# A change to a kernel

A Trainium2 kernel in raw Bass. Each change is traced through the code before it is run; then its result is given, and at the end why.

## The inputs

From the reference program:

~~~python
D_MODEL = 1024
BATCH = 1
SEQ = 256
DEPTH = 4
N_MIXERS = 3
N_A_LAYERS = (DEPTH + 2) // 3
N_B_LAYERS = (DEPTH + 1) // 3
N_C_LAYERS = DEPTH // 3
RMS_EPS = 1e-6
A_EXPAND = 128
A_HEADS = D_MODEL // A_EXPAND
A_HEAD_V = D_MODEL // A_HEADS
A_CHUNK = 64
B_HEAD_DIM = 128
B_HEADS = D_MODEL // B_HEAD_DIM
B_BLOCK = 256
B_TOPK = 3
B_QUERY_BLOCK = 128
REL_BUCKETS = 32
REL_MAX_DISTANCE = 1024
C_WINDOWS = (2, 4, 8, 16)
C_GROUPS = len(C_WINDOWS)
C_GROUP_DIM = D_MODEL // C_GROUPS
D_FF = 4 * D_MODEL
kernel_name = "hybrid_hgrn2_moba_pool_decoder"
_drawn_inputs = setup_inputs
def setup_inputs(seed: int = 0) -> dict:
    key = jax.random.key(seed)
    ks = jax.random.split(key, 16)
    def nrm(k, shape, fan_in):
        return jax.random.normal(k, shape, jnp.float32) * (fan_in ** -0.5)
    def gain(k, shape, s=0.05):
        return 1.0 + s * jax.random.normal(k, shape, jnp.float32)
    return {
        'x': jax.random.normal(ks[0], (BATCH, SEQ, D_MODEL), jnp.float32),
        'norm_mix': gain(ks[1], (DEPTH, D_MODEL)),
        'norm_mlp': gain(ks[2], (DEPTH, D_MODEL)),
        'norm_final': gain(ks[3], (D_MODEL,)),
        'a_w_in': nrm(ks[4], (N_A_LAYERS, D_MODEL, 4 * D_MODEL), D_MODEL),
        'a_lower_bound': jax.random.normal(ks[5], (N_A_LAYERS, A_HEADS * A_EXPAND), jnp.float32),
        'a_head_norm': gain(ks[6], (N_A_LAYERS, A_HEAD_V)),
        'a_w_out': nrm(ks[7], (N_A_LAYERS, D_MODEL, D_MODEL), D_MODEL),
        'b_w_qkv': nrm(ks[8], (N_B_LAYERS, D_MODEL, 3 * D_MODEL), D_MODEL),
        'b_w_out': nrm(ks[9], (N_B_LAYERS, D_MODEL, D_MODEL), D_MODEL),
        'rel_bias': 0.3 * jax.random.normal(ks[10], (REL_BUCKETS, B_HEADS), jnp.float32),
        'c_w_group': nrm(ks[11], (N_C_LAYERS, C_GROUPS, C_GROUP_DIM, C_GROUP_DIM), C_GROUP_DIM),
        'c_scale': gain(ks[12], (N_C_LAYERS, D_MODEL), 0.1),
        'mlp_w1': nrm(ks[13], (DEPTH, D_MODEL, D_FF), D_MODEL),
        'mlp_w2': nrm(ks[14], (DEPTH, D_FF, D_MODEL), D_FF),
    }
def setup_inputs(seed=0):
    import zlib
    import numpy as np
    out = dict(_drawn_inputs(seed))
    spreads = {}
    factors = {'a_lower_bound': 3.053}
    for name, (base, spread) in spreads.items():
        noise = np.random.default_rng([zlib.crc32(name.encode()), seed]).standard_normal(out[name].shape)
        drawn = base * np.exp(spread * noise) if base else spread * noise
        out[name] = __import__('jax').numpy.asarray(drawn.astype(out[name].dtype))
    for name, factor in factors.items():
        out[name] = (out[name] * factor).astype(out[name].dtype)
    return out
~~~

## The kernel

This version passes the check below. Parts that the changes do not touch are left out, as marked.

~~~python
from contextlib import ExitStack
import numpy as np
import concourse.bass as bass
from concourse import mybir
P = 128
ALU = mybir.AluOpType
ACT = mybir.ActivationFunctionType
AX = mybir.AxisListType
F32 = mybir.dt.float32
F32R = mybir.dt.float32r
U8 = mybir.dt.uint8
SEQ, D, DFF, DEPTH, HEADS, BUCKETS = 256, 1024, 4096, 4, 8, 32
KT = D // P
# ... lines 14 to 71 left out
def build_decoder(nc, x, norm_mix, norm_mlp, norm_final, a_w_in, a_lower_bound, a_head_norm, a_w_out,
# ... lines 73 to 81 left out
    for layer in range(DEPTH):
# ... lines 83 to 96 left out
    for layer in range(DEPTH):
# ... lines 98 to 104 left out
    with ctx:
        def sb(name, shape, dt=F32):
            return ctx.enter_context(nc.sbuf_tensor(name, shape, dt))
        def sem(name):
            return ctx.enter_context(nc.semaphore(name))
        raw = sb("raw", [P, 2, 2, 2048])
        whi = sb("whi", [P, 2, 2, 2048], F32R)
        wlo = sb("wlo", [P, 2, 2, 2048], F32R)
        xT = sb("xT", [P, KT, SEQ])
        hn = sb("hn", [P, KT, SEQ])
        xhl = sb("xhl", [P, KT, 2, SEQ], F32R)
        xh, xl = xhl[:, :, 0, :], xhl[:, :, 1, :]
        rstd = sb("rstd", [P, SEQ])
        ident = sb("ident", [P, P])
        ones = sb("ones", [P, P])
# ... lines 120 to 155 left out
        hn_flat = hn[:, :, :].rearrange("p a b -> p (a b)")
# ... lines 157 to 183 left out
        x_gained = carve(4096, KT, SEQ)
# ... lines 185 to 187 left out
        hb_pair = ctx.enter_context(nc.psum_tensor("hb", [P, 2, 512], F32))
        hb = [hb_pair[:, i, :] for i in range(2)]
        acc = [ctx.enter_context(nc.psum_tensor(f"acc{i}", [P, 512], F32)) for i in range(4)]
        misc_pair = ctx.enter_context(nc.psum_tensor("misc", [P, 2, 512], F32))
        misc = [misc_pair[:, i, :] for i in range(2)]
        bias_dram = nc.dram_tensor("bias_rows", [HEADS, 2 * SEQ], F32, kind="Internal").ap()
        raw_in = [[sem(f"raw_in{p}{u}") for u in range(2)] for p in range(2)]
        hi_done, lo_done, down_done = sem("hi_done"), sem("lo_done"), sem("down_done")
        bank_ready, bank_free = sem("bank_ready"), sem("bank_free")
        acc_ready, y_sb, back_mm = sem("acc_ready"), sem("y_sb"), sem("back_mm")
        x_ready, sq_ready, sum_ready, ms_mm = sem("x_ready"), sem("sq_ready"), sem("sum_ready"), sem("ms_mm")
        rstd_ready, hn_done = sem("rstd_ready"), sem("hn_done")
# ... lines 200 to 225 left out
        def w_k(t, g, kt, lo, hi):
            return t[:, g % 2, kt // 4, kt % 4 * CH + lo:kt % 4 * CH + hi]
# ... lines 228 to 231 left out
        def gain_col(n, f):
            if n == 2 * DEPTH:
# ... lines 234 to 237 left out
        def used(g):
            for layer in range(DEPTH):
# ... lines 240 to 246 left out
                    elif name != "mlp":
                        found = bank_ready, b + 2 * k + 2, 0
                    elif k == 2 * NCH - 1:
                        found = acc_ready, 4 * (layer + 1), 0
                    elif k > 1 and k % 2 == 0:
                        found = down_done, (NCH - 1) * layer + k // 2, 2
                    else:
                        found = bank_ready, b + 2 * (k if k < 2 else (k + 1) // 2) + 2, 4
            return found
        def o_count(layer):
# ... lines 257 to 264 stand in the diff
            return acc[3] if n % 2 else misc[0]
        after_quarter = [(0,), (1,), (2, 3), (4,), (5,), (6, 7), (8,), (9,), (10, 11), (12,), (13,), (14, 15), (), (), (), ()]
        def wait_level_taken(eng, j, level):
            quad, at = divmod(level, 8)
            if at == 7:
                eng.wait_ge(cross_sb, 2 * j + quad + 1)
            else:
                eng.wait_ge(g_read, 14 * j + 7 * quad + at + 1)
        @block.sync
        def _(sp):
            sp.dma_start(x_tok, x[0].rearrange("(t p) d -> p t d", p=P)).then_inc(x_in, 16)
            sp.dma_start(gain_rows[0:32, :], norm_mix.rearrange("l (f p) -> (l f) p", p=P)).then_inc(const_in, 16)
            sp.dma_start(gain_rows[32:64, :], norm_mlp.rearrange("l (f p) -> (l f) p", p=P)).then_inc(const_in, 16)
# ... lines 278 to 280 left out
            def load(g, src=None):
                for u in range(2):
                    if g >= 2:
                        sp.wait_ge(lo_done, 2 * (g - 2) + u + 1)
# ... lines 285 to 293 left out
            for layer in range(DEPTH):
# ... lines 295 to 314 left out
                with sp.Fori(0, (NCH - 2) // 2) as it:
                    for c in range(4):
                        g = g0 + 3 + c
                        for u in range(2):
# ... lines 319 to 324 left out
                            sp.wait_ge(lo_done, 8 * it + (2 * (g - 2) + u + 1))
# ... lines 326 to 341 left out
        def _(pe):
            def ones_mm(n):
# ... lines 344 to 346 left out
                for i in range(2):
                    mm = pe.matmul(ms_bank(n)[:, 0:SEQ], ones[:, :], hn[:, i, :], start=i == 0, stop=i == 1)
                mm.then_inc(ms_mm, 1)
            def token_column(n):
                pe.wait_ge(rstd_ready, n + 1)
                for t in range(TT):
                    mm = pe.transpose(misc[1][:, t * P:(t + 1) * P], rstd[:, t * P:(t + 1) * P], ident[:, :])
# ... lines 354 to 367 left out
            def need_weights(g, u):
                pe.wait_ge(lo_done, 2 * g + u + 1)
            def need_x(n, f):
                if (n, f) not in seen:
                    seen.add((n, f))
                    pe.wait_ge(xl_done, 8 * n + f + 1)
# ... lines 374 to 378 left out
            def t_block(g, bank, half, fcol, need, k0=0, k1=KT, x_=(xh, xl)):
                o = bank[:, half * SEQ:(half + 1) * SEQ]
                for kt in range(k0, k1):
# ... lines 382 to 384 left out
                    h, l = (w_k(t, g, kt, fcol * P, (fcol + 1) * P) for t in (whi, wlo))
                    pe.matmul(o, h, x_[0][:, kt, :], start=kt == 0 and half == 0, stop=False,
                              skip_group_check=True)
                    pe.matmul(o, h, x_[1][:, kt, :], start=False, stop=False, skip_group_check=True)
                    mm = pe.matmul(o, l, x_[0][:, kt, :], start=False, stop=kt == KT - 1,
                                   skip_group_check=True)
                return mm
            def w_half(g, bank, t, k0, k1, need):
                for kt in range(k0, k1):
# ... lines 394 to 396 left out
                    h, l = (w_k(x_, g, kt, 0, CH) for x_ in (whi, wlo))
                    xs, ls = xh[:, kt, t * P:(t + 1) * P], xl[:, kt, t * P:(t + 1) * P]
                    pe.matmul(bank[:, :], xs, h, start=kt == 0, stop=False)
                    pe.matmul(bank[:, :], xs, l, start=False, stop=False)
                    mm = pe.matmul(bank[:, :], ls, h, start=False, stop=kt == KT - 1)
                return mm
            def group(kind, g, k, last_read, need, between=lambda: None, banks=hb, x_=(xh, xl),
                      early=False):
                if early:
                    for q in range(2):
                        for i in range(2):
# ... lines 408 to 416 left out
                            between()
                    return
                for i in range(2):
                    last_read(k + i)
                    for q in range(2):
                        if kind == "T":
                            mm = t_block(g, banks[i], q, 2 * i + q, need, 0, KT, x_)
                        else:
                            mm = w_half(g, banks[i], i, 4 * q, 4 * q + 4, need)
                        if q:
# ... lines 427 to 456 stand in the diff
                    for t in range(TT):
                        o = acc[2 * c + t][:, :]
                        for kt in range(4):
                            if c == 0 and t == 0 and kt % 2 == 0:
                                pe.wait_ge(lo_done, lo_at + (kt // 2 + 1))
                                pe.wait_ge(hl_done, hl_at + (kt // 2 + 1))
                            at = kt % 2 * D + c * CH
                            h, l = (w[:, g % 2, kt // 2, at:at + CH] for w in (whi, wlo))
                            ys, yl = (y[:, par, kt, t * P:(t + 1) * P] for y in (hh, hl))
                            pe.matmul(o, ys, h, start=first and kt == 0, stop=False, skip_group_check=True)
                            pe.matmul(o, ys, l, start=False, stop=False, skip_group_check=True)
                            mm = pe.matmul(o, yl, h, start=False, stop=last and kt == 3, skip_group_check=True)
# ... lines 469 to 474 left out
            def back_transposes(layer, c):
                pe.wait_ge(y_sb, 4 * layer + 2 * c + 2)
                for k in (2 * c, 2 * c + 1):
                    for f in (2 * k, 2 * k + 1):
                        for t in range(TT):
                            at = (f % 2 * TT + t) * P
                            mm = pe.transpose(out_banks[k][:, at:at + P], y_tok[:, 2 * c + t, f % 4 * P:(f % 4 + 1) * P],
# ... lines 482 to 485 left out
            pe.transpose(misc[1][:, 0:82], gain_rows, ident[0:82, 0:82]).then_inc(gains_T, 1)
            pe.wait_ge(x_in, 16)
            for f in range(KT):
# ... lines 489 to 502 left out
            for layer in range(DEPTH):
                n = mix_norm(layer)
                g0, b0 = first_group[f"in{layer}"], first_bank[f"in{layer}"]
                need = lambda kt, n=n: need_x(n, kt)
                j = layer // 3
                if layer % 3 == 0:
# ... lines 509 to 514 left out
                    group("W", g0, 0, acc_read, need, norm_steps(n), acc[0:2], early=True)
                    group("W", g0 + 1, 2, lambda k: None, need, banks=acc[2:4])
                    def k_transposes(c):
# ... lines 518 to 522 left out
                        for h in range(2):
                            for t in range(TT):
                                mm = pe.transpose(misc[c % 2][:, (h * TT + t) * P:(h * TT + t + 1) * P],
# ... lines 526 to 552 left out
                    def diagonal_products(quad):
# ... lines 554 to 557 left out
                        for tile in range(TT):
                            gb = acc[tile] if quad else misc[tile]
# ... lines 560 to 563 left out
                    def quad_outputs(quad):
                        pe.wait_ge(part_done, 2 * j + quad + 1)
                        pe.wait_ge(cross_sb, 2 * j + quad + 1)
                        pe.wait_ge(bank_free, free_count(layer) + 8)
                        for p in (2 * quad, 2 * quad + 1):
                            for i in range(2):
                                h = 2 * p + i
                                o = o_banks[p][:, i * SEQ:(i + 1) * SEQ]
                                v0, v1 = (v[:, t, h * P:(h + 1) * P] for t in range(TT))
                                pe.matmul(o, v0, att[:, h % 4, 0:2, :], start=True, stop=False, skip_group_check=True)
                                mm = pe.matmul(o[:, P:SEQ], v1, att[:, h % 4, 2, :], start=False, stop=True,
                                               skip_group_check=True)
                            mm.then_inc(o_mm, 1)
                    def oms_step(p):
                        pe.wait_ge(osq_done, 4 * j + p + 1)
                        if p < 2:
                            pe.wait_ge(diag_read, 4 * j + 3 + p)
                        else:
                            pe.wait_ge(ors_done, 4 * j + p - 1)
                        pe.matmul(ms_banks[p][:, :], ones[:, :], o_r_at[p], start=True, stop=True)\
                            .then_inc(oms_mm, 1)
# ... lines 585 to 598 left out
                    if layer == 0:
                        e_step(0)
                        e_step(1)
                    group("T", g0 + 3, 6, free, need, q_steps)
                    if layer == 3:
                        e_step(2)
                        e_step(3)
                    k_transposes(2)
                    k_transposes(3)
                    pe.wait_ge(silu_done, 8 * j + 2)
# ... lines 609 to 615 stand in the diff
                        if quarters[0] in also:
                            also[quarters[0]]()
                        quarters[0] += 1
                    for c, kind in enumerate("WWTT"):
                        group(kind, g0 + 4 + c, 8 + 2 * c, free, need, some_steps)
                    go = first_group[f"out{layer}"]
                    def out_half(k, half):
                        for q in range(2):
                            f = 2 * k + q
                            mm = t_block(go + f // 4, out_banks[k], q, f % 4, need_out, 4 * half, 4 * half + 4, (oh, ol))
                        return mm
                    asked = set()
                    def need_out(kt):
# ... lines 629 to 639 stand in the diff
                        out_half(k, 1).then_inc(bank_ready, 1)
                elif layer % 3 == 1:
                    pe.wait_ge(tab_in, 32)
                    pe.wait_ge(pool_const, 6)
                    pe.wait_ge(y_sb, 4 * (layer - 1) + 3)
                    pe.matmul(acc[2][0:HEADS, :], tab[:, :], bucket, start=True, stop=True).then_inc(bias_row_mm, 1)
                    def s_step(h):
                        s = acc[h % 2]
                        pe.wait_ge(bank_free, free_count(layer) + 4 * (h // 4 + 1))
                        if h == 0:
# ... lines 650 to 656 left out
                        pe.matmul(s[:, P:2 * P], ident_r[:, :], bh[:, h, 0:P], start=True, stop=False,
                                  skip_group_check=True)
                        pe.matmul(s[:, P:2 * P], ident_r[:, :], bl[:, h, 0:P], start=False, stop=False,
                                  skip_group_check=True)
                        pe.matmul(s[:, 2 * P:3 * P], ident_r[:, :], bh[:, h, own], start=False, stop=False,
                                  skip_group_check=True)
                        pe.matmul(s[:, 2 * P:3 * P], ident_r[:, :], bl[:, h, own], start=False, stop=False,
                                  skip_group_check=True)
                        mm = pe.matmul(s[:, P:3 * P], qT[:, h, P:SEQ], kT[:, h, :], start=False, stop=True,
                                       skip_group_check=True)
# ... lines 667 to 675 left out
                    quarter = [0]
                    def some_steps():
                        h, odd = divmod(quarter[0], 2)
# ... lines 679 to 682 left out
                        quarter[0] += 1
# ... lines 684 to 688 left out
                    for c in range(6):
                        group("TTTTWW"[c], g0 + c, 2 * c, bank_wait, need,
                              some_steps if c else norm_steps(n, some_steps), hb if c else acc[0:2], early=c == 0)
                    while quarter[0] < 2 * (HEADS + 5):
# ... lines 693 to 697 left out
                if layer % 3 == 1:
# ... lines 699 to 705 left out
                    for c in range(2):
                        group("T", go + c, 2 * c, lambda k: None, need_o_once, banks=out_banks[2 * c:2 * c + 2],
                              x_=(oh, ol))
                elif layer % 3 == 2:
                    for c in range(2):
                        for t in range(TT):
# ... lines 712 to 715 left out
                            for i in range(2):
                                o = acc[2 * c + t][:, i * SEQ:(i + 1) * SEQ]
                                need_weights(g0, c)
                                for kt in range(2):
# ... lines 720 to 722 left out
                                    h, l = (w[:, g0 % 2, c, at:at + SEQ] for w in (whi, wlo))
                                    xs, ls = (x_[:, f, t * P:(t + 1) * P] for x_ in (xh, xl))
# ... lines 725 to 730 left out
                    for k in range(4):
                        pe.wait_ge(yl_done, 2 * (k // 2) + 2)
                        for i in range(2):
                            f = 2 * k + i
                            o = out_banks[k][:, i * SEQ:(i + 1) * SEQ]
                            for t in range(TT):
                                for y in (yh, yl):
                                    at = 1024 + k % 2 * 512 + t * SEQ
                                    mm = pe.matmul(o, y[:, t, f * P:(f + 1) * P],
                                                   whi[:, g0 % 2, k // 2, at:at + SEQ],
# ... lines 741 to 748 left out
                with pe.Fori(0, (NCH - 2) // 2) as it:
                    for c in range(2):
                        mlp_up(layer, g + 3 + 2 * c, 8 * it + 2 * (g + 3 + 2 * c), 4 * it + (hl0 + 4 + 2 * c))
                        mlp_down(layer, g + 4 + 2 * c, (1 + c) % 2, 8 * it + 2 * (g + 4 + 2 * c),
                                 4 * it + (hl0 + 2 * (1 + c)))
                mlp_down(layer, g + 2 * NCH - 1, 1, 2 * (g + 2 * NCH - 1), hl0 + 2 * NCH - 2, last=True)
                if layer == DEPTH - 1:
                    back_transposes(layer, 1)
            n = 2 * DEPTH
            for f in range(KT):
                pe.wait_ge(sq_ready, 2 * n + f // 4 + 1)
                if f == 0:
                    pe.wait_ge(rstd_ready, n)
                mm = pe.matmul(hb[0][:, 0:SEQ], ones[:, :], hn[:, f, :], start=f == 0, stop=f == KT - 1)
            mm.then_inc(ms_mm, 1)
            for t in range(TT):
                for c in range(2):
                    for f in range(4 * c, 4 * c + 4):
                        pe.wait_ge(hn_done, 2 * t + c + 1)
                        mm = pe.transpose(acc[2 * t + c][:, f % 4 * P:(f % 4 + 1) * P],
                                          hn[:, f, t * P:(t + 1) * P], ident[:, :])
                    mm.then_inc(out_mm, 1)
        @block.scalar
        def _(act):
            ch = Chain(act, act_chain)
            act.add_instruction(mybir.InstLoadActFuncSet(name=nc.get_next_instruction_name(), engine=act.engine,
                                                         act_func_set_id=LN_EXP_SET, ins=[], outs=[]))
            def split_unit(g, u, it=None, n=2048):
                loads = 16 * (g // 2 + 1)
                act.wait_ge(raw_in[g % 2][u], loads if it is None else 32 * it + loads)
                if g >= 2:
                    signal, at, step = used(g - 2)
                    act.wait_ge(signal, at if it is None else step * it + at)
                act.activation(whi[:, g % 2, u, 0:n], raw[:, g % 2, u, 0:n], ACT.Copy).then_inc(hi_done, 1)
            def split(g, it=None, n=2048):
                for u in range(2):
                    split_unit(g, u, it, n)
            def take_x(n, between={}):
                for f in range(KT):
                    act.wait_ge(x_ready, 4 * n + f // 2 + 1)
                    if n < 2 * DEPTH:
                        if f == 0 and n == 0:
                            act.wait_ge(gains_sb, 1)
                        act.activation(xh[:, f, :], xT[:, f, :], ACT.Copy, scale=gains[:, gain_col(n, f):gain_col(n, f) + 1])\
                            .then_inc(xh_done, 1)
                    if f in between:
                        between[f]()
                    if f % 4 == 3:
                        fs = slice(f - 3, f + 1)
                        act.activation(hn[:, fs, :], xT[:, fs, :], ACT.Square).then_inc(sq_ready, 1)
# ... lines 799 to 805 left out
            take_x(0, {3: lambda: split_unit(0, 0), 5: lambda: split_unit(0, 1)})
# ... lines 807 to 822 left out
            for layer in range(DEPTH):
# ... lines 824 to 830 left out
                if layer % 3 == 0:
# ... lines 832 to 864 left out
                    def kT_copy(k):
                        act.wait_ge(kT_mm, 4 * j + k + 1)
                        act.activation(kq[:, k // 2, :, 2 * (k % 2):2 * (k % 2) + 2, :].rearrange("p t h x -> p h t x"),
                                       misc[k % 2][:, :].rearrange("p (h t x) -> p h t x", h=2, t=TT), ACT.Copy)\
                            .then_inc(kT_sb, 1)
                    for c in range(2):
                        gate_a(c, 0)
                        split_unit(g0 + 2 + c, 0)
                        if c:
                            split_unit(g0 + 3, 1)
                        gate_a(c, 1)
                        if not c:
                            split_unit(g0 + 2, 1)
# ... lines 878 to 899 left out
                    def v_copy(i):
                        c, t = divmod(i, 2)
                        act.wait_ge(bank_ready, b0 + 9 + i)
                        act.activation(v[:, t, c * CH:(c + 1) * CH], hb[t][:, :], ACT.Copy, scale=rcol[:, t:t + 1])\
# ... lines 904 to 911 left out
                    def o_squares(p):
                        act.wait_ge(o_mm, o_count(layer) + p + 1)
                        if p == 0:
                            act.wait_ge(p_done, 16 * j + 14)
                        act.activation(o_r_at[p], o_banks[p][:, :], ACT.Square).then_inc(osq_done, 1)
                    def o_rstd(p):
                        act.wait_ge(oms_mm, 4 * j + p + 1)
                        r = o_r_at[p]
                        ch.did(act.activation(r, ms_banks[p][:, :], ACT.Ln, scale=1.0 / P, bias=eps_col[:, :]))
                        ch.settle()
                        act.activation(r, r, ACT.Exp, scale=-0.5).then_inc(ors_done, 1)
                    def o_hi(p):
                        act.wait_ge(on_done, 4 * j + p + 1)
                        act.activation(oh[:, 2 * p:2 * p + 2, :], gz[p].rearrange("p (a b) -> p a b", a=2),
                                       ACT.Copy).then_inc(oh_done, 1)
# ... lines 927 to 936 left out
                    split_unit(g0 + 4, 0)
# ... lines 938 to 941 left out
                    split_unit(g0 + 4, 1)
# ... lines 943 to 946 left out
                    out0 = first_group[f"out{layer}"]
                    for quarter in range(16):
                        if quarter % 2 == 0:
                            split_unit(g0 + 5 + quarter // 4, quarter // 2 % 2)
                        for level in after_quarter[quarter]:
# ... lines 952 to 954 left out
                        if quarter in (1, 3):
                            late_silu_a(6 + quarter // 2)
                        if quarter in (2, 4):
                            gate_silu_b()
                        if quarter in (1, 3, 5, 7):
                            v_copy(quarter // 2)
                        if quarter == 5:
                            cross_copy(0)
                        if quarter in (10, 12, 14):
                            gate_silu_a(quarter // 2 - 5)
                        if quarter in (11, 13, 15):
                            gate_silu_b()
                        if quarter == 11:
                            o_squares(0)
                            o_squares(1)
                            cross_copy(1)
                        if quarter == 12:
# ... lines 972 to 989 stand in the diff
                        if h >= 2:
                            act.wait_ge(p_mm, h - 1)
                        for t, cs in ((0, slice(0, P)), (1, slice(P, 3 * P))):
                            k = 2 * (h % 2) + t
                            ins = act.activation(probs[:, h % 2, cs], acc[h % 2][:, cs], ACT.Exp,
                                                 bias=small[:, 4 + k:5 + k], accum_out=small[:, 8 + k:9 + k])
                            ins.then_inc(sexp, 1)
                    def pt_copy(h):
                        act.wait_ge(p_mm, h + 1)
                        act.activation(pT[:, h, :], acc[2 + h % 2][:, 0:3 * P], ACT.Copy).then_inc(p_sb, 1)
                    for k in range(12):
                        if k > 1:
                            split_unit(g0 + 1 + k // 2, k % 2)
# ... lines 1003 to 1011 left out
                        act.wait_ge(o_mm, o_count(layer) + p + 1)
                        act.activation(oh[:, 2 * p:2 * p + 2, :],
                                       o_banks[p][:, :].rearrange("p (a b) -> p a b", a=2), ACT.Copy)\
                            .then_inc(oh_done, 1)
                    split(g0 + 7)
                else:
                    act.wait_ge(col_ready, n // 2 + 1)
                    for c in range(2):
                        for t in range(TT):
                            act.wait_ge(bank_ready, b0 + 2 * c + t + 1)
# ... lines 1022 to 1028 stand in the diff
                    for i in range(2):
                        act.wait_ge(bank_ready, b_at + (i + 1))
                        if not first:
                            act.wait_ge(hh_done, r_at + (i - 1))
                        act.activation(act_u[:, i, :].rearrange("p (a b) -> p a b", a=2), up_pairs[i][:, :, SEQ:2 * SEQ],
                                       ACT.Copy).then_inc(low_sb, 1)
                        if first and i == 0:
                            rms(n + 1)
                        act.wait_ge(scaled_done, r_at + (i + 1))
                        if not first:
                            act.wait_ge(hl_done, r_at + (i - 1))
# ... lines 1040 to 1072 left out
                    y_copy(i)
                take_x(n + 2, {1: lambda: y_copy(3)})
            rms(2 * DEPTH)
        @block.vector
        def _(dve):
            ch = Chain(dve, dve_chain)
            def split_unit(g, u, it=None, n=2048):
                at = 2 * g + u + 1
                dve.wait_ge(hi_done, at if it is None else 8 * it + at)
                dve.tensor_tensor(wlo[:, g % 2, u, 0:n], raw[:, g % 2, u, 0:n],
                                  whi[:, g % 2, u, 0:n].bitcast(F32), ALU.subtract).then_inc(lo_done, 1)
# ... lines 1084 to 1090 stand in the diff
                                                    scalar=gains[:, gain_col(n, f):gain_col(n, f) + 1],
                                                    in1=xh[:, f, :].bitcast(F32), op0=ALU.mult, op1=ALU.subtract),
# ... lines 1093 to 1103 stand in the diff
                ch.settle()
            dve.wait_ge(pool_const, 6)
            dve.wait_ge(gains_T, 1)
            ch.did(dve.tensor_copy(gains[:, :], misc[1][:, 0:82]), gains_sb)
            ch.settle()
            def start(k):
                dve.wait_ge(xT_mm, k + 1)
                z = acc[k][:, :].rearrange("p (a b) -> p a b", a=2)
                ch.did(dve.tensor_copy(xT[:, 2 * k:2 * k + 2, 0:P], z[:, :, 0:P]))
                ch.did(dve.tensor_copy(xT[:, 2 * k:2 * k + 2, P:SEQ], z[:, :, SEQ - 1:P - 1:-1]), x_ready)
# ... lines 1114 to 1116 left out
            take_x(0, lambda k: None, {2: lambda: split_unit(0, 0), 3: lambda: split_unit(0, 1)})
# ... lines 1118 to 1127 left out
            for layer in range(DEPTH):
# ... lines 1129 to 1131 left out
                split_unit(g0 + 1, 0)
                if layer % 3 == 2:
                    column(n)
                else:
                    split_unit(g0 + 1, 1)
                if layer % 3 == 0:
                    column(n)
                if layer % 3 == 0:
# ... lines 1140 to 1169 left out
                    def silu_z(k, z):
                        dve.wait_ge(bank_ready, b0 + k + 1)
                        ch.did(dve.tensor_tensor(z.rearrange("p t (h x) -> p h t x", h=2),
                                                 hb[k % 2][:, :].rearrange("p (h t x) -> p h t x", h=2, t=TT),
# ... lines 1174 to 1187 left out
                    def gate_z(p):
# ... lines 1189 to 1192 left out
                        ch.did(dve.tensor_tensor(gz[p].rearrange("p (a b) -> p a b", a=2),
                                                 hb[p % 2][:, :].rearrange("p (a b) -> p a b", a=2),
# ... lines 1195 to 1209 left out
                    for c in range(2):
                        gate_a(c, 0)
                        split_unit(g0 + 2 + c, 0)
                        if c:
                            silu_z(4, q_bank(4))
                            split_unit(g0 + 3, 1)
                        gate_a(c, 1)
                        if not c:
                            split_unit(g0 + 2, 1)
# ... lines 1219 to 1237 left out
                    split_unit(g0 + 4, 0)
# ... lines 1239 to 1241 left out
                    split_unit(g0 + 4, 1)
# ... lines 1243 to 1277 left out
                    def diagonals(quad):
# ... lines 1279 to 1282 left out
                        for tile in range(TT):
                            dve.wait_ge(diag_mm, 4 * j + 2 * quad + tile + 1)
                            own = (acc if quad else misc)[tile][:, :].rearrange("p (h x) -> p h x", h=4)
# ... lines 1286 to 1291 left out
                    out0 = first_group[f"out{layer}"]
                    def o_norm(p):
                        dve.wait_ge(ors_done, 4 * j + p + 1)
                        ch.settle()
                        r = o_r_at[p]
                        ch.did(dve.tensor_tensor(r, o_banks[p][:, :], r, ALU.mult))
                        ch.settle()
                        ch.did(dve.scalar_tensor_tensor(out=gz[p], in0=r, scalar=gains[:, 80 + j:81 + j], in1=gz[p],
                                                        op0=ALU.mult, op1=ALU.mult), on_done)
                    def o_lo(p):
                        dve.wait_ge(oh_done, o_count(layer) + p + 1)
                        ch.did(dve.tensor_tensor(ol[:, 2 * p:2 * p + 2, :], gz[p].rearrange("p (a b) -> p a b", a=2),
                                                 oh[:, 2 * p:2 * p + 2, :].bitcast(F32), ALU.subtract), ol_done)
                    operands(0)
                    operands(1)
                    for quarter in range(16):
                        if quarter % 2 == 0:
                            split_unit(g0 + 5 + quarter // 4, quarter // 2 % 2)
                        for level in after_quarter[quarter]:
# ... lines 1311 to 1316 left out
                        if quarter in (1, 3):
                            late_silu_a(6 + quarter // 2)
                        if quarter in (2, 4):
                            late_silu_b(5 + quarter // 2)
                        if quarter == 2:
                            diagonals(0)
                        if quarter in (10, 12, 14):
                            gate_silu_a(quarter // 2 - 5)
                        if quarter in (11, 13, 15):
                            gate_silu_b(quarter // 2 - 5)
                        if quarter == 11:
                            part_tiles(1)
                        if quarter == 10:
                            diagonals(1)
# ... lines 1331 to 1349 stand in the diff
                    def row_max(h):
                        dve.wait_ge(s_mm, h + 1)
                        k = 2 * (h % 2)
                        if h >= 2:
                            dve.wait_ge(sexp, 2 * (h - 1))
                            ch.settle()
                        ch.did(dve.tensor_reduce(small[:, k:k + 1], acc[h % 2][:, 0:P], AX.X, ALU.max))
                        ch.did(dve.tensor_reduce(small[:, k + 1:k + 2], acc[h % 2][:, P:3 * P], AX.X, ALU.max))
                        ch.settle()
                        ch.did(dve.tensor_scalar(small[:, 4 + k:6 + k], small[:, k:k + 2], -1.0, None, ALU.mult), smax)
# ... lines 1360 to 1369 left out
                    def empty(k):
# ... lines 1371 to 1374 left out
                        z = (hb if c else acc)[i][:, :].rearrange("p (a b) -> p a b", a=2)
                        if c >= 4:
                            ins = dve.tensor_scalar(v[:, i, (c - 4) * CH:(c - 3) * CH], hb[i][:, :],
# ... lines 1378 to 1384 left out
                    for k in range(12):
                        if k:
                            empty(k - 1)
                        if k > 1:
                            split_unit(g0 + 1 + k // 2, k % 2)
# ... lines 1390 to 1402 left out
                else:
# ... lines 1404 to 1410 left out
                    split_unit(g0 + 1, 1)
                    dve.wait_ge(inv_in, 16)
                bo = first_bank.get(f"out{layer}")
                def mixed(k):
                    if layer % 3 == 2:
                        dve.wait_ge(pool_mm, k + 1)
                        z = scaled[:, k % 2, :].rearrange("p (a b) -> p a b", a=2)
                        ch.did(dve.tensor_tensor(z, out_banks[k][:, :].rearrange("p (a b) -> p a b", a=2),
# ... lines 1419 to 1423 left out
                    if layer % 3 == 2:
                        for i in range(2):
                            f = 2 * k + i
                            ins = dve.scalar_tensor_tensor(out=xT[:, f, :], in0=z[:, i, :],
                                                           scalar=gains[:, 72 + f:73 + f], in1=xT[:, f, :],
                                                           op0=ALU.mult, op1=ALU.add)
                            ch.did(ins, x_ready if i else None)
                    else:
                        ob = out_banks[k]
                        ch.did(dve.tensor_tensor(xT[:, pair, :], ob[:, :].rearrange("p (a b) -> p a b", a=2),
# ... lines 1434 to 1440 stand in the diff
                    for i in range(2):
                        z = act_u[:, i, :].rearrange("p (a b) -> p a b", a=2)
                        dve.wait_ge(low_sb, r_at + (i + 1))
                        dve.tensor_tensor(z, up_pairs[i][:, :, 0:SEQ], z, ALU.add)\
                            .then_inc(summed, 1)
                        if first and i == 0:
                            dve.wait_ge(rstd_ready, n + 2)
                        dve.wait_ge(summed, r_at + (i + 1))
                        dve.scalar_tensor_tensor(out=z, in0=z, scalar=0.0,
                                                 in1=rstd[:, :].rearrange("p (a b) -> p a b", a=1)
# ... lines 1451 to 1483 left out
                def mlp_out(k):
                    dve.wait_ge(back_mm, 4 * layer + k + 1)
                    ch.did(dve.tensor_tensor(xT[:, 2 * k:2 * k + 2, :], out_banks[k][:, :].rearrange("p (a b) -> p a b", a=2),
                                             xT[:, 2 * k:2 * k + 2, :], ALU.add), x_ready)
                    ch.settle()
                def gained(k):
                    for f in (2 * k, 2 * k + 1):
                        col = gain_col(2 * DEPTH, f)
                        ch.did(dve.tensor_scalar(x_gained[:, f, :], xT[:, f, :], gains[:, col:col + 1], None, ALU.mult))
                take_x(n + 2, mlp_out, {k: lambda k=k: gained(k) for k in range(4)} if layer == DEPTH - 1 else {})
            dve.wait_ge(rstd_ready, 2 * DEPTH + 1)
            ch.settle()
            for t, own in ((0, slice(0, P)), (1, slice(SEQ - 1, P - 1, -1))):
                for c in range(2):
                    fs = slice(4 * c, 4 * c + 4)
                    r = rstd[:, own].rearrange("p (a b) -> p a b", a=1).to_broadcast([P, 4, P])
                    ch.did(dve.tensor_tensor(hn[:, fs, t * P:(t + 1) * P], x_gained[:, fs, own], r, ALU.mult), hn_done)
# ... lines 1501 to 1505 left out
        def _(pool):
# ... lines 1507 to 1514 left out
            ch.did(pool.memset(ones[:, :], 1.0), pool_const)
# ... lines 1516 to 1525 left out
            def sum_squares(n):
# ... lines 1527 to 1530 left out
                ch.did(pool.tensor_tensor(hn[:, 0:2, :], hn[:, 0:2, :], hn[:, 2:4, :], ALU.add))
                pool.wait_ge(sq_ready, 2 * n + 2)
                ch.settle()
                ch.did(pool.tensor_tensor(hn[:, 4:6, :], hn[:, 4:6, :], hn[:, 6:8, :], ALU.add))
                ch.settle()
                ch.did(pool.tensor_tensor(hn[:, 0:2, :], hn[:, 0:2, :], hn[:, 4:6, :], ALU.add), sum_ready)
            sum_squares(0)
            for layer in range(DEPTH):
# ... lines 1539 to 1547 left out
                if layer < DEPTH - 1:
# ... lines 1549 to 1569 left out
~~~

## The check

Each version is built for the chip and then run in the instruction-level simulator with its race detector on. The run must end, and the outputs must be finite and agree with the reference within bounds. A version can fail by a data race, a semaphore race, a deadlock, NaN or inf, wrong values, a read of memory that it has not written, or a refusal by the build. The simulator fills memory that was never written with NaN and refuses most reads of bytes that still belong to an earlier tile. The race detector takes semaphore waits and drains, with what follows from them, as order. Queue order serves between TensorE's matmuls and transposes, except in the row-tile case below; on another engine it does not order a compute instruction's write after an earlier compute instruction's read, whatever the distance. It also counts as data races, when nothing orders them, two engines on one PSUM bank and 32-partition quadrant, reads included; two matmuls from different row tiles of one tiling mode into one bank and quadrant; and two Pool instructions in which different Q7 cores both read or both write the same 16 partitions, the cores being counted from each operand's start partition. A wait on an engine's compute instruction covers its earlier compute instructions. Most reads of SBUF or PSUM bytes last written under another tensor's name are refused, padding included.

## Change 1, to the kernel above

~~~diff
--- before.py
+++ after.py
@@ -257,8 +257,8 @@
             return {0: 0, 1: 4, 3: 8}[layer]
         o_banks = [misc[0], misc[1], acc[2], acc[3]]
         ms_banks = [acc[0], acc[1], acc[0], acc[1]]
-        out_banks = [hb[0], hb[1], misc[0], misc[1]]
-        up_pairs = [hb_pair, misc_pair]
+        out_banks = [misc[0], misc[1], hb[0], hb[1]]
+        up_pairs = [misc_pair, hb_pair]
         def ms_bank(n):
             if n == 2 * DEPTH:
                 return hb[0]
@@ -427,30 +427,37 @@
                             mm.then_inc(bank_ready, 1)
                         between()
             def mlp_up(layer, g, lo_at, r_at=None):
-                def tile(f, k0, k1):
-                    o = out_banks[f]
-                    for kt in range(k0, k1):
-                        need_x(2 * layer + 1, kt)
-                        if f == 0 and kt % 4 == 0:
-                            pe.wait_ge(lo_done, lo_at + (kt // 4 + 1))
-                        h, l = (w_k(t, g, kt, f * P, (f + 1) * P) for t in (whi, wlo))
-                        pe.matmul(o[:, :], h, xhl[:, kt, :, :], start=kt == 0, stop=False, skip_group_check=True)
-                        mm = pe.matmul(o[:, 0:SEQ], l, xh[:, kt, :], start=False, stop=kt == KT - 1,
-                                       skip_group_check=True)
-                    return mm
+                def wide(f, kt):
+                    need_x(2 * layer + 1, kt)
+                    return pe.matmul(out_banks[f][:, :], w_k(whi, g, kt, f * P, (f + 1) * P), xhl[:, kt, :, :],
+                                     start=kt == 0, stop=False, skip_group_check=True)
+                def narrow(f, kt):
+                    return pe.matmul(out_banks[f][:, 0:SEQ], w_k(wlo, g, kt, f * P, (f + 1) * P), xh[:, kt, :],
+                                     start=False, stop=kt == KT - 1, skip_group_check=True)
                 if r_at is None:
                     for half in range(2):
+                        kts = range(4 * half, 4 * half + 4)
+                        pe.wait_ge(hi_done, lo_at + half + 1)
                         for f in range(4):
                             if half == 0:
                                 pe.wait_ge(x_ready, 4 * (2 * layer + 1) + 1 + f)
-                            mm = tile(f, 4 * half, 4 * half + 4)
+                            for kt in kts:
+                                wide(f, kt)
+                        pe.wait_ge(lo_done, lo_at + half + 1)
+                        for f in range(4):
+                            for kt in kts:
+                                mm = narrow(f, kt)
                             if half and f % 2:
                                 mm.then_inc(bank_ready, 1)
                     return
                 for i in range(2):
                     pe.wait_ge(summed, r_at + (i - 1))
                     for q in range(2):
-                        mm = tile(2 * i + q, 0, KT)
+                        for kt in range(KT):
+                            if i == 0 and q == 0 and kt % 4 == 0:
+                                pe.wait_ge(lo_done, lo_at + (kt // 4 + 1))
+                            wide(2 * i + q, kt)
+                            mm = narrow(2 * i + q, kt)
                     mm.then_inc(bank_ready, 1)
             def mlp_down(layer, g, par, lo_at, hl_at, first=False, last=False):
                 for c in range(2):
@@ -609,7 +616,8 @@
                     e_step(4)
                     e_step(5)
                     also = {1: lambda: diagonal_products(0), 9: lambda: quad_outputs(0), 10: lambda: diagonal_products(1),
-                            12: lambda: (oms_step(0), oms_step(1)), 13: lambda: quad_outputs(1)}
+                            12: lambda: (quad_outputs(1), oms_step(0), oms_step(1)),
+                            14: lambda: (oms_step(2), oms_step(3))}
                     def some_steps(quarters=[0]):
                         for level in after_quarter[quarters[0]]:
                             level_step(level)
@@ -629,11 +637,9 @@
                         if kt // 2 not in asked:
                             asked.add(kt // 2)
                             pe.wait_ge(ol_done, o_count(layer) + kt // 2 + 1)
+                    out_half(0, 0)
+                    out_half(1, 0)
                     pe.wait_ge(bank_free, free_count(layer) + 12)
-                    out_half(0, 0)
-                    oms_step(2)
-                    oms_step(3)
-                    out_half(1, 0)
                     out_half(2, 0)
                     out_half(3, 0)
                     for k in range(4):
@@ -972,18 +978,19 @@
                             o_rstd(0)
                             o_rstd(1)
                         if quarter == 13:
+                            o_squares(2)
+                            o_squares(3)
                             o_hi(0)
                             o_hi(1)
+                        if quarter == 14:
+                            o_rstd(2)
+                            o_rstd(3)
+                    o_hi(2)
+                    split_unit(out0 + 1, 0)
                     gate_silu_a(3)
-                    o_squares(2)
-                    o_squares(3)
                     gate_silu_b()
-                    split_unit(out0 + 1, 0)
-                    o_rstd(2)
-                    o_rstd(3)
+                    o_hi(3)
                     split_unit(out0 + 1, 1)
-                    o_hi(2)
-                    o_hi(3)
                 elif layer % 3 == 1:
                     def softmax(h):
                         act.wait_ge(smax, h + 1)
@@ -1022,7 +1029,7 @@
                             act.activation(yh[:, t, c * CH:(c + 1) * CH], acc[2 * c + t][:, :], ACT.Copy,
                                            scale=rcol[:, t:t + 1]).then_inc(yh_done, 1)
                 g = first_group[f"mlp{layer}"]
-                take_x(n + 1, {} if layer % 3 == 2 else {1: lambda: split_unit(g, 0), 5: lambda: split_unit(g, 1)})
+                take_x(n + 1, {} if layer % 3 == 2 else {1: lambda: split_unit(g, 0), 3: lambda: split_unit(g, 1)})
                 g, b = first_group[f"mlp{layer}"], first_bank[f"mlp{layer}"]
                 r0 = 2 * NCH * layer
                 def hidden(par, b_at, r_at, down_at=None, first=False):
@@ -1084,7 +1091,7 @@
             def split(g, it=None, n=2048):
                 for u in range(2):
                     split_unit(g, u, it, n)
-            def take_x(n, update, between={}):
+            def take_x(n, update, between={}, early=()):
                 def lo(f):
                     dve.wait_ge(xh_done, 8 * n + f + 1)
                     ch.did(dve.scalar_tensor_tensor(out=xl[:, f, :], in0=xT[:, f, :],
@@ -1093,11 +1100,15 @@
                            xl_done)
                 for k in range(4):
                     update(k)
-                    if n < 2 * DEPTH and k % 2:
-                        for f in range(2 * k - 2, 2 * k + 2):
+                    if k == 0:
+                        for f in early:
                             lo(f)
                     if k in between:
                         between[k]()
+                    if n < 2 * DEPTH and k % 2:
+                        for f in range(2 * k - 2, 2 * k + 2):
+                            if f not in early:
+                                lo(f)
             def column(n):
                 dve.wait_ge(col_mm, n // 2 + 1)
                 ch.did(dve.tensor_copy(rcol[:, :], misc[1][:, 0:SEQ:P]), col_ready)
@@ -1331,19 +1342,20 @@
                         if quarter == 13:
                             o_norm(0)
                             o_norm(1)
+                        if quarter == 15:
+                            o_norm(2)
+                            o_lo(2)
                         if quarter in (9, 11, 13, 15):
                             gate_z(quarter // 2 - 4)
                         if quarter == 13:
                             o_lo(0)
                             o_lo(1)
+                    split_unit(out0 + 1, 0)
                     gate_silu_a(3)
-                    split_unit(out0 + 1, 0)
                     gate_silu_b(3)
-                    o_norm(2)
                     o_norm(3)
+                    o_lo(3)
                     split_unit(out0 + 1, 1)
-                    o_lo(2)
-                    o_lo(3)
                 elif layer % 3 == 1:
                     dve.wait_ge(bias_row_mm, 1)
                     ch.did(dve.tensor_copy(bias_row, acc[2][0:HEADS, :]), bias_row_sb)
@@ -1434,7 +1446,10 @@
                                                  xT[:, pair, :], ALU.add), x_ready)
                     ch.settle()
                 g = first_group[f"mlp{layer}"]
-                take_x(n + 1, mixed, {} if layer % 3 == 2 else {1: lambda: split_unit(g, 0), 2: lambda: split_unit(g, 1)})
+                if layer % 3 == 2:
+                    take_x(n + 1, mixed)
+                else:
+                    take_x(n + 1, mixed, {1: lambda: split_unit(g, 0), 2: lambda: split_unit(g, 1)}, (0, 1))
                 g = first_group[f"mlp{layer}"]
                 r0 = 2 * NCH * layer
                 def hidden(par, r_at, first=False):
~~~

### Trace

1. The hunks, in order.
 - `out_banks` becomes `[misc[0], misc[1], hb[0], hb[1]]` and `up_pairs` becomes `[misc_pair, hb_pair]`.
 - `mlp_up` splits into `wide` and `narrow`; the first call gains `hi_done` waits.
 - In `also`, `quad_outputs(1)` moves from 13 to 12, and `oms_step(2)`/`(3)` move to 14.
 - `out_half(0, 0)` and `out_half(1, 0)` now precede the `bank_free` wait; the two `oms_step` calls leave that place.
 - ACT: `o_squares(2/3)` at quarter 13, `o_rstd(2/3)` at 14, `o_hi(2)` before the `out0 + 1` split; in `take_x(n + 1)` the second split moves from f=5 to f=3.
 - DVE `take_x` gains `early`, and `between` now runs before the `lo` calls.
 - DVE: `o_norm(2)` and `o_lo(2)` move to quarter 15; the tail is reordered; `take_x(n + 1)` passes `(0, 1)`.

2. Does the quad-output move stall? PE levels end at quarter 11, `(14,15)`. At 12, `quad_outputs(1)` waits on `part_done` 2j+2 (DVE quarter 11), `cross_sb` 2j+2 (ACT quarter 11) and `bank_free` +8. `oms_step(0)` then needs `osq_done` (ACT 11) and `diag_read` 4j+3 (DVE 10). ACT 13 runs `o_squares(2)` after `o_mm` +3; PE 14 waits for `osq_done` 4j+3 and 4j+4 from there; ACT 14 takes `oms_mm` 4j+3. Nothing in that chain waits on a later PE quarter. `acc[0]` is reused by `oms_step(2)` after `ors_done` 4j+1, which follows the `Ln` read. No cycle in the printed lines.

3. Does the DVE/ACT tail cross? DVE quarter 15: `gate_silu_b(2)`, `o_norm(2)` (waits `ors_done` 4j+3 from ACT 14), `o_lo(2)` (waits `oh_done` +3). ACT reaches `o_hi(2)` after its own quarter 15, needing `on_done` 4j+3, which DVE issues before its `o_lo(2)`. Then ACT splits `out0 + 1`, needing `bank_ready` of the fourth group, for which PE needs only earlier frees. `o_norm(3)`, then `o_hi(3)`, then `o_lo(3)` follow in order. The counts of `on_done`, `oh_done` and `ol_done` rise 0, 1, 2, 3. The placement of `o_r_at` lies in left-out lines; no guess is made.

4. Is `out_half(0, 0)` safe on `misc[0]`, which is `o_banks[0]`? `need_out` waits `ol_done` o_count+1 before the first matmul. `o_lo(0)` follows `o_norm(0)` and `o_norm(1)` on DVE, so both `misc` reads are finished; ACT's square is earlier through `osq_done` and `ors_done`. `out_half(2, 0)` on `hb[0]` stands after `bank_free` +12. Closed.

5. Layer 1: `group("T", go, ...)` now writes `misc` first, with `last_read` empty. Its guard is `need_o_once`, whose body is left out. If it follows `ol_done`, the `misc` reads precede the write; the printed lines show nothing against it.

6. `mlp_up`, first call. The `hi_done` wait at `lo_at + half + 1` uses the same numbering as DVE's `2 * g + u + 1`. `wide(f, 0)` starts bank f after `x_ready` 4(2l+1)+1+f, hence after `mixed(f)` read that same bank. `narrow` adds to columns 0 to 255 afterwards. The increments after f=1 and f=3 cover their pairs. In the loop form the order is unchanged. Closed.

7. `take_x(n + 1)`: DVE k=0 runs `mixed(0)`, then `lo(0)` and `lo(1)` on `xh_done` 8n+1 and 8n+2; ACT supplies these at f=0 and 1. At k=1 `split_unit(g, 0)` waits for ACT's f=1 split; at k=2 `split_unit(g, 1)` waits for ACT's f=3 split, which needs only `x_ready` 4n+2. `xl_done` keeps order f=0..7. For n=0, ACT's splits at f=3 and f=5 precede the DVE ones with no back edge. Closed.

8. Absolute uses of `hb` and `misc` after the swap. `ones_mm` for even n writes `misc[0]`, now bank 0 of the previous `mlp_out`. It follows `sum_ready`, which needs both `sq_ready` halves, hence all four `mlp_out` calls. Closed. In layer 2, `yl_done` follows `col_ready`, so the `misc[1]` column read is over before `out_banks[1]` is written.

9. The final norm uses a literal: `pe.matmul(hb[0][:, 0:SEQ], ones[:, :], hn[:, f, :], start=f == 0, ...)`. At f=0 it waits `sq_ready` 2n+1 = 17 and `rstd_ready` 8. Which `mlp_out` does 17 imply? ACT's `take_x(8)` issues the first Square at f=3, after `x_ready` 4·8+3//2+1 = 34. `x_ready` 33 and 34 come from `mlp_out(0)` and `mlp_out(1)`. Before the change `hb[0]` was `out_banks[0]`, read by `mlp_out(0)`, so this was ordered.

10. Now `hb[0]` is `out_banks[2]`. `back_transposes(3, 1)` writes k=2 into it, and `mlp_out(2)` reads it on DVE after `back_mm` 4·3+3 = 15, raising `x_ready` to 35. Does anything else make PE wait for 35? The loop's second `sq_ready` value, 18, is asked at f=4 only, after four matmuls into `hb[0]`. `rstd_ready` 8 belongs to the preceding norm. `y_sb` concerns ACT's y copies, which `back_transposes(3, 1)` waits for before it writes. So the f=0 write with `start=True` and the DVE read in `mlp_out(2)` touch the same bank, columns and partitions with no order. The Trainium skill's PSUM page says two engines on one bank and quadrant at once collide, and that guarding must go by bank.

11. Could DVE timing close it? `gained(1)` sits between `mlp_out(1)` and `mlp_out(2)`, while ACT does f=2 to f=3 and the Square; timing gives no semaphore order either way. If PE came first, columns 0 to 255 of the k=2 transposes would be overwritten, so wrong values are a possible consequence.

12. Weighing: steps 2 to 8 show no stall or race in the printed lines. The fault of steps 9 and 10 lacks an ordering edge on every schedule, and the detector works from waits. The forecast is a data race on `hb[0]` between the final sum of squares on TensorE and the last layer's `mlp_out(2)` on VectorE.

Verdict before the run: it fails with a data race (chance of passing: 5 in 100).

### Result

The version failed with a data race.

~~~text
PsumBankConflict: PSUM bank conflict (core 0): PE WRITE(hb) and the earlier DVE READ(hb) both use PSUM bank 0, partitions 0-31, and nothing orders them: the earlier instruction is DVE instruction #795 and engine PE is only synchronized with DVE instructions through #792.
Prior Instruction I-9461 : DVE TensorTensor wait:S[back_mm]>=15 out=[dt.float32@xT_set+1024:[[2048, 128], [1, 512]]] in=[dt.float32@hb_set:[[1024, 128], [1, 512]], dt.float32@xT_set+1024:[[2048, 128], [1, 512]]] op=AluOpType.add  update:S[x_ready]++1
Current Instruction I-6269 :  PE Matmult wait:S[rstd_ready]>=8 out=[dt.float32@hb_set:[[1024, 128], [1, 256]]] in=[dt.float32@hn_set:[[2048, 128], [1, 256]], dt.float32@ones_set:[[128, 128], [1, 128]]] start_tensor_calc=True stop_tensor_calc=False tile_size=(128, 128) tile_position=(0, 0) 
~~~

## Trying a fix

Steps 9 and 10 found this fault: the `Matmult` waiting `rstd_ready` >= 8 is the f=0 write of `hb[0]`, and the `TensorTensor` waiting `back_mm` >= 15, DVE #795, is `mlp_out(2)`. PE is synchronized only through #792, so it lacks that instruction's `x_ready` increment, the 35th.

~~~diff
--- before.py
+++ after.py
@@ -766,4 +766,5 @@
                 if f == 0:
                     pe.wait_ge(rstd_ready, n)
+                    pe.wait_ge(x_ready, 4 * n + 3)
                 mm = pe.matmul(hb[0][:, 0:SEQ], ones[:, :], hn[:, f, :], start=f == 0, stop=f == KT - 1)
             mm.then_inc(ms_mm, 1)
~~~

With n = 8 the new wait asks for 35, the count that `mlp_out(2)` raises after reading `hb[0]`; the f=0 write then follows that read. `mlp_out(2)` needs only `back_mm` 15, issued earlier on PE, so no cycle arises. `mlp_out(3)` reads `hb[1]`, another bank. The new swap order leaves the final `Ln` bank unchanged. The remaining risk is a later fault hidden by this one, in left-out lines or in the values; it looks small. Chance of passing: 88 in 100.

The patched version passed the check.

The run confirms that the wait for 35 orders the reported pair; the patched version was not run on a chip. The patch cures the fault and gives up overlap of `mlp_out(2)` with the sum over f=0 to 3. By the printed lines, moving the literal and `ms_bank(8)` to `misc[0]` would avoid the pair too, because `sq_ready` 17 already covers the read by `mlp_out(0)`; this rests on `rms` reading `ms_bank(8)`. The forecast's "needs only `back_mm` 15" is too strong: that is the instruction's own wait, and `gained(1)` and earlier DVE work precede it in the queue. No printed line of that work waits for the final sum, so there is still no cycle. Its `Ln` bank rests on left-out `rms`.

## Why change 1 failed

The deciding rule, order between two engines on one PSUM bank and quadrant, stands in the check's description and on the Trainium skill's PSUM page. Before the change the literal named `out_banks[0]`, whose reader `mlp_out(0)` was inside the existing wait. A chip would be exposed too: that page reports an error and wrong reads on overlap, and an early matmul would overwrite transposes not yet added. Actual chip timing is not run.

The trace in hindsight. The forecast was right, by the right cause. Steps 9 and 10 decided it: their counts hold, and the message names that pair. Step 10's "at f=4 only" is false: the loop asks for 18 at f=4 to 7, though first at f=4, too late for the f=0 write.

Step 7 is false in "which needs only `x_ready` 4n+2". ACT's `split_unit` at f=3 also waits `raw_in` and, for g >= 2, the signal from `used(g - 2)`.

Step 3 is false in "for which PE needs only earlier frees". Entries 12 and 14 of `also` run between the blocks of the fourth group, so its last `bank_ready` also follows the waits of `quad_outputs(1)` and of the four `oms_step` calls.

Step 5 rested on the left-out `need_o_once`. Step 8 rested on left-out waits in `ones_mm` and on the left-out producer of `yl_done`. Step 3 left `o_r_at` unread. The patched version keeps all of these and passes, so the check finds no fault in what steps 2 to 8 left open; it does not show what the left-out lines hold. The overwrite named in step 11 is not shown by the message.

To carry over. When a change permutes a list of PSUM banks, look for uses of the same banks by literal name, and recompute for each which accesses of the bank by other engines, reads and writes alike, its existing waits cover.
